# A change to a kernel

A Trainium2 kernel in raw Bass. Each change is traced through the code before it is run; then its result is given, and at the end why.

## The inputs

From the reference program:

~~~python
D_MODEL = 1024
BATCH = 1
SEQ = 128
DEPTH = 1
DEC_BATCH = 1
DEC_SEQ = 512
PAST_LEN = 128
GRID_W = 64
ROPE_BASE = 10000.0
RET_HEADS = 4
RET_DK = 128
RET_DV = 256
RET_CHUNK = 128
DIFF_HEADS = 8
DIFF_DH = 64
Q_BLOCK = 128
FFN_HIDDEN = -(-8 * D_MODEL // (3 * 256)) * 256
RET_QK_W = RET_HEADS * RET_DK
RET_V_W = RET_HEADS * RET_DV
DIFF_QK_W = DIFF_HEADS * 2 * DIFF_DH
DIFF_V_W = DIFF_HEADS * 2 * DIFF_DH
W_IN_COLS = 2 * RET_QK_W + 2 * RET_V_W + 2 * DIFF_QK_W + DIFF_V_W + 2 * D_MODEL
RMS_EPS = 1e-6
GN_EPS = 1e-5
kernel_name = "hybrid_retention_diffattn_dit_step"
~~~

The reference program's inputs, by name, type and shape:

~~~text
x_prompt: float32 [1, 128, 1024]
x_sample: float32 [1, 512, 1024]
state_ret_fwd: float32 [1, 1, 4, 128, 256]
state_ret_bwd: float32 [1, 1, 4, 128, 256]
cache_diff_k: float32 [1, 1, 128, 8, 2, 64]
cache_diff_v: float32 [1, 1, 128, 8, 128]
c: float32 [1, 1024]
c_ctx: float32 [1024]
norm1_g: float32 [1, 1024]
norm2_g: float32 [1, 1024]
w_ada: float32 [1, 1024, 6144]
b_ada: float32 [1, 6144]
w_in: float32 [1, 1024, 8192]
b_gate: float32 [1, 2048]
ret_decay_fwd: float32 [1, 4]
ret_decay_bwd: float32 [1, 4]
ret_gn_g: float32 [1, 1024]
w_ret_out: float32 [1, 1024, 1024]
diff_lambda_q1: float32 [1, 64]
diff_lambda_k1: float32 [1, 64]
diff_lambda_q2: float32 [1, 64]
diff_lambda_k2: float32 [1, 64]
diff_subln_g: float32 [1, 128]
w_diff_out: float32 [1, 1024, 1024]
w_o: float32 [1, 1024, 1024]
w_ffn_gate: float32 [1, 1024, 2816]
w_ffn_up: float32 [1, 1024, 2816]
w_ffn_down: float32 [1, 2816, 1024]
final_norm_g: float32 [1024]
~~~

## The kernel

This version passes the check below. Parts that the changes do not touch are left out, as marked.

~~~python
from contextlib import ExitStack
import numpy as np
import concourse.bass as bass
from concourse import mybir
F32 = mybir.dt.float32
F32R = mybir.dt.float32r
ACT = mybir.ActivationFunctionType
ALU = mybir.AluOpType
AX = mybir.AxisListType
P = 128
D = 1024
KT = D // P
LAT_TILES = 4
TILES = 5
LAT = LAT_TILES * P
TOK = TILES * P
HALF = TOK // 2
UC = 256
BANK = 512
RH = 4
RDV = 256
DH = 8
# ... lines 23 to 31 left out
PHASES = [("qk_r", 4, "act", "act"), ("v_r", 4, "act", "act"), ("g_r", 4, "act", "act"),
          ("gate_r", 4, "act", "act"), ("gate_d", 4, "act", "act"), ("ret_out", 4, "dve", "dve"),
          ("q_d", 4, "act", "act"), ("k_d", 4, "act", "act"), ("v_d", 4, "act", "act"),
# ... lines 35 to 37 left out
WIDE = ("v_r", "g_r", "v_d", "w_o", "down0", "down1", "down2")
WC = 2 * UC
WIDE_BANKS = ((0, 1, 2, 6, 7), (3, 4, 5, 6, 7))
def wide_ready(name, i, t):
    return (2 * WIDE.index(name) + i) * LAT_TILES + t + 1
def lay_out_phases():
    first, count, reader, before, start = {}, {}, {}, {}, {}
    unit, total = 0, {"act": 2, "dve": 2}
    last = [("act", 2), ("dve", 2)]
    for name, n, *readers in PHASES:
        first[name], count[name], reader[name] = unit, n, readers
        before[name] = list(last)
        start[name] = dict(total)
        same = readers[0] == readers[1]
        if name in WIDE:
# ... lines 53 to 55 left out
            continue
        for s in range(2):
            last[s] = (readers[s], total[readers[s]] + (2 * n - 2 + 2 * s if same else n))
        for e in set(readers):
            total[e] += 2 * n if same else n
        unit += n
    return first, count, reader, before, start
FIRST, COUNT, READER, BEFORE, START = lay_out_phases()
ADA_FIRST = {"gate_r": 0, "gate_d": 4, "ret_out": 8, "v_d": 12}
AHEAD = 1
# ... lines 66 to 72 stand in the diff
    r = READER[name]
    if r[0] == r[1]:
        return i * 4 + (START[name][r[0]] + 2 * par + j + 1)
    return i * 2 + (START[name][r[par]] + j + 1)
def unit_of(name, i, par):
# ... lines 78 to 85 stand in the diff
        ctx.enter_context(nc.sbuf_tensor("arena", [P, arena_bytes // 4], F32))
        origin = nc.sbuf_base - arena_bytes
        def at(name, kb, shape, dt=F32):
            return nc.alloc_sbuf_tensor_at(name, shape, dt, offset=origin + int(kb * KB))
        def small(name, shape, dt=F32):
            return ctx.enter_context(nc.sbuf_tensor(name, shape, dt))
        def sem(name):
            return ctx.enter_context(nc.semaphore(name))
        H, W, A, B, Y, M, S = 0, 40, 88, 128, 148, 168, 188
        h_hi = at("h_hi", H, [P, KT, TOK], F32R)
        h_lo = at("h_lo", H + 20, [P, KT, TOK], F32R)
        mod_rows = at("mod_rows", H + 24, [2, 2 * D])
        o_nat = at("o_nat", H, [P, TILES, D])
        k_out = at("k_out", H + 16, [P, D])
        probs = at("probs", H + 20, [P, 3, 2, TOK])
        mix_hi = at("mix_hi", H, [P, KT, TOK], F32R)
        mix_lo = at("mix_lo", H + 20, [P, KT, TOK], F32R)
        h2_hi = at("h2_hi", H, [P, KT, TOK], F32R)
        h2_lo = at("h2_lo", H + 20, [P, KT, TOK], F32R)
# ... lines 105 to 115 left out
        qk_r = at("qk_r", A, [P, 2 * RH, TOK])
        v_r = at("v_r", A + 20, [P, TILES, D])
        yg_hi = at("yg_hi", A, [P, KT, TOK], F32R)
        yg_lo = at("yg_lo", A + 20, [P, KT, TOK], F32R)
        qk_d = at("qk_d", A, [P, 2 * DH, TOK])
        od_hi = at("od_hi", A, [P, KT, TOK], F32R)
        od_lo = at("od_lo", A + 20, [P, KT, TOK], F32R)
        hid_hi = at("hid_hi", A, [P, KT, TOK], F32R)
        hid_lo = at("hid_lo", A + 20, [P, KT, TOK], F32R)
        rope = at("rope", B, [P, 2, LAT])
        swapped = at("swapped", B + 4, [P, 2, LAT])
        rope_tmp = at("rope_tmp", B + 8, [P, 2, LAT])
        g_r = at("g_r", B, [P, TILES, D])
        v_d = at("v_d", B, [P, TILES, D])
        gate_row = at("gate_row", B, [P, 4, D])
        fin_g = at("fin_g", B + 16, [P, D])
        ada_a = [at(f"ada_a{s}", Y + 8 * s if s < 5 else H + 8 * (s - 5), [P, KT, UC]) for s in range(8)]
        y_nat = at("y_nat", Y, [P, TILES, D])
        gate_d = at("gate_d", Y, [P, KT, TOK])
        x1 = at("x1", Y, [P, TILES, D])
        k_fb = at("k_fb", M, [P, 2, TILES, P])
        q_fb = at("q_fb", M + 5, [P, 2, LAT_TILES, P])
        state = at("state", M + 9, [P, 2, LAT_TILES, RDV])
        s_ends = at("s_ends", M + 17, [P, 2, RDV])
        mixT = at("mixT", M, [P, KT, TOK])
        diag_r = at("diag_r", M, [P, TILES, P])
        silu_g = at("silu_g", M, [P, 2, TOK])
        hid_f = at("hid_f", M + 5, [P, 2, TOK])
        gated = at("gated", M + 10, [P, 2, WC])
        junk2 = at("junk2", M + 16, [P, D])
        kc_T = at("kc_T", S, [P, DH, P])
        decay = at("decay", S + 4, [P, RH, P])
        w_q = at("w_q", S + 6, [P, 2, RH, P])
        v_cache = at("v_cache", S + 4, [P, D])
        hf = at("hf", S + 10, [P, 3, TOK])
        ada_b = [at(f"ada_b{s}", S + 4 + 4 * s, [P, KT // 2, UC]) for s in range(2)]
        ada_acc = at("ada_acc", S + 12, [P, 2, 2, UC])
        k_head = at("k_head", S + 10, [P, TOK])
        s_dec = at("s_dec", S + 12.5, [P, TILES, P])
# ... lines 155 to 162 stand in the diff
        mod = small("mod", [P, 48, 2])
        silu_c = small("silu_c", [P, KT, 2])
        sc = small("sc", [P, KT, 2])
        stats = small("stats", [P, 40])
        rstd = small("rstd", [P, 40])
        pos_col = small("pos_col", [P, 2])
        w_k = small("w_k", [P, 2, RH])
        lg = small("lg", [P, 2, RH])
        gam_c = small("gam_c", [P, 2, RH])
        lamv = small("lamv", [P, 3])
        sm = small("sm", [P, 8, 7])
        prime = small("prime", [P, 16])
        sub_gain = small("sub_gain", [P, 1])
        spare = small("spare", [P, 3])
        ones_col = small("ones_col", [P, 1])
        mean_var = stats[:, :].rearrange("p (n c) -> p n c", c=2)
        psum = ctx.enter_context(nc.psum_tensor("psum", [P, 8 * BANK], F32))
# ... lines 180 to 186 stand in the diff
        def in_halves(x):
            return x.rearrange("p (b c) -> p b c", b=2)
        def one_tile(x, n):
            return x[:, bass.ds(n, 1), :].rearrange("p a (b c) -> p (a b) c", b=2)
        def last_keys_T(n):
            return bank(3 * (n % 2) + 1, P, P)
        w_landed = [sem(f"w_landed{s}") for s in range(2)]
        w_hi_done, w_lo_done = sem("w_hi_done"), sem("w_lo_done")
        mm_done = sem("mm_done")
        freed = {"act": sem("freed_act"), "dve": sem("freed_dve")}
# ... lines 197 to 201 left out
        r_ctx_out, vd_stored, k_stored, stored = sem("r_ctx_out"), sem("vd_stored"), sem("k_stored"), sem("stored")
# ... lines 203 to 224 left out
        at_s, at_max, at_e = sem("at_s"), sem("at_max"), sem("at_e")
        at_r, at_f, at_w, at_a, at_T, at_aT, at_o = (sem(n) for n in ("at_r", "at_f", "at_w", "at_a", "at_T", "at_aT", "at_o"))
        at_oc, at_oe, at_shared = sem("at_oc"), sem("at_oe"), sem("at_shared")
        at_av = sem("at_av")
# ... lines 229 to 242 left out
        def pe_wait_unit(pe, name, i, par):
            r, val = BEFORE[name][par]
            pe.wait_ge(freed[r], val)
# ... lines 246 to 254 left out
        def pe_ada_sums(pe, name, i, par):
            pe.wait_ge(ada_step, i * 32 + (16 * (ADA_FIRST[name] + par) + 32))
            return sums_over_partitions(pe, par, bank(4 * par + 3, 4, HALF))
        def pe_T_unit(pe, name, i, par, hi, lo, split=None):
            for j in range(2):
                cs = slice(j * P, (j + 1) * P)
                for k in range(KT):
                    if split and par == 0 and j == 0:
                        pe.wait_ge(split[0], split[1] + k + 1)
                    for n, (w, x) in enumerate(((w_lo[par], hi), (w_hi[par], lo), (w_hi[par], hi))):
                        for h in range(2):
                            last = pe.matmul(bank(4 * par + 2 * j + h, HALF), w[:, k, cs],
# ... lines 267 to 273 left out
        def pe_wide(pe, name, hi, lo, kt=KT, split=None):
            r, half = READER[name][0], kt // 2
            def wait_free(i, t):
                if i == 0 and t in (0, LAT_TILES - 1):
                    e, val = BEFORE[name][t // (LAT_TILES - 1)]
                    pe.wait_ge(freed[e], val)
                if i == 1 and t >= LAT_TILES - 1:
# ... lines 281 to 283 left out
            def products(i, par, t, kk):
                k, ts = par * half + kk, slice(t * P, (t + 1) * P)
                for n, (w, x) in enumerate(((w_lo[par], hi), (w_hi[par], lo), (w_hi[par], hi))):
                    last = pe.matmul(bank(WIDE_BANKS[i][t]), x[:, k, ts], wide(w, kk),
                                     start=(k == 0 and n == 0), stop=(k == kt - 1 and n == 2))
                return last
            for i in range(COUNT[name] // 2):
                for par in range(2):
# ... lines 292 to 299 left out
                    else:
                        for t in range(TILES):
# ... lines 302 to 307 left out
                            if par == 1 and t < LAT_TILES:
                                last.then_inc(wide_done, 1)
                    if name in ADA_FIRST:
# ... lines 311 to 313 left out
                        last = sums_over_partitions(pe, par, bank(ada_wide_bank(i, par), 4))
# ... lines 315 to 317 left out
        def wait_tile(engine, name, i, t):
            if t < LAT_TILES:
# ... lines 320 to 327 left out
        def pe_to_T(pe, which, src, diagonals=None):
# ... lines 329 to 333 left out
            for k in range(KT):
# ... lines 335 to 337 left out
                for t in range(TILES):
                    out, x = bank(b + t // 4, P, (t % 4) * P), src[:, t, k * P:(k + 1) * P]
# ... lines 340 to 343 left out
        def in_pair(k):
            return psum[:, 2 * (k % 4) * BANK:2 * (k % 4) * BANK + TOK]
        def modulated(which, shift, k, c, cs):
            return hf[:, k % 3, cs], in_pair(k)[:, cs], sc[:, k, c:c + 1], mod[:, shift + k, c:c + 1]
        def act_to_T_shifted(act, which, hi, shift):
            q = n2t[which]
            def modulate(k):
# ... lines 351 to 353 left out
                out, x, scale, bias = modulated(which, shift, k, 1, slice(LAT, TOK))
                act.activation(out, x, ACT.Identity, scale=scale, bias=bias).then_inc(q["f"], 1)
# ... lines 356 to 363 left out
        def dve_to_T_shifted(dve, which, hi, lo, shift):
            q = n2t[which]
            dve.wait_ge(q["scale"], 1)
            for k in range(KT + 2):
                if k < KT:
# ... lines 369 to 371 left out
                    out, x, scale, bias = modulated(which, shift, k, 0, slice(0, LAT))
                    dve.tensor_scalar(out, x, scale, bias, ALU.mult, ALU.add).then_inc(q["f2"], 1)
# ... lines 374 to 382 left out
        def dve_to_T(dve, which, hi, lo, scale):
            q = n2t[which]
            for k in range(KT):
                dve.wait_ge(q["hi"], k + 1)
                dve.scalar_tensor_tensor(lo[:, k, :], in_pair(k), scale(k), hi[:, k, :].bitcast(F32),
                                         ALU.mult, ALU.subtract).then_inc(q["lo"], 1)
# ... lines 389 to 401 left out
        def _(sp):
# ... lines 403 to 405 left out
            sp.dma_start(x_nat[:, 0:LAT_TILES, :], a["x_sample"][0].rearrange("(t p) c -> p t c", p=P)).then_inc(ld_x, 16)
            sp.dma_start(x_nat[:, LAT_TILES, :], a["x_prompt"][0]).then_inc(ld_x, 16)
# ... lines 408 to 419 left out
            def stream(name, sources):
                with sp.Fori(0, COUNT[name] // 2) as i:
                    for s, (view, col, stride, kt) in enumerate(sources):
                        c = sp.snap(i * stride + col)
                        sp.wait_ge(w_lo_done, unit_of(name, i, s) - 1)
                        sp.dma_start(w_raw[s][:, 0:kt, :], view[:, 0:kt, bass.ds(c, UC)]).then_inc(w_landed[s], 16)
            def columns(view, col, kt=KT):
                return [(view, col, 2 * UC, kt), (view, col + UC, 2 * UC, kt)]
            def stream_wide(name, view, col, kt=KT):
                half = kt // 2
                for i in range(COUNT[name] // 2):
                    for s in range(2):
                        sp.wait_ge(w_lo_done, unit_of(name, i, s) - 1)
                        c = col + i * WC
# ... lines 434 to 444 left out
            stream_wide("v_d", w_in, 5120)
# ... lines 446 to 451 left out
            for t in range(TILES):
                sp.wait_ge(y_done, t + 1)
                dst = o["y_prompt"][0] if t == LAT_TILES else o["y_sample"][0, t * P:(t + 1) * P, :]
# ... lines 455 to 457 left out
            sp.wait_ge(k_stored, 16)
            sp.wait_ge(r_ctx_out, RH * 32)
        @block.gpsimd
        def _(pool):
# ... lines 462 to 477 left out
            def swap_halves(name, qk, size, first, tile0, i, par):
                pool.wait_ge(freed["act"], freed_after(name, i, par, 1))
                pool.wait_ge(rope_done, i * 2 + (first + par + AHEAD))
                tile = i * 4 + (tile0 + 2 * par)
                for r in range(0, P, size):
                    f = r + size if (r // size) % 2 == 0 else r - size
                    pool.dma_start(swapped[r:r + size, :, :], qk[f:f + size, bass.ds(tile, 2), 0:LAT]).then_inc(rope_in, 16)
# ... lines 485 to 492 left out
            def weigh_queries(h):
                q = qk_r[:, bass.ds(h, 1), 0:LAT].rearrange("p a (c i) -> p (a c) i", i=P)
                for n in range(2):
                    w = w_q[:, n, bass.ds(h, 1), :].to_broadcast([P, LAT_TILES, P])
                    pool.tensor_tensor(q_fb[:, n, :, :], q, w, ALU.mult).then_inc(r_q, 1)
            def place_ends():
                for n, c in enumerate((0, LAT_TILES - 1)):
# ... lines 500 to 519 left out
            load_ada("v_d", 0, 0)
            for name, first, tile0 in (("q_d", 4, 0), ("k_d", 8, DH)):
                with pool.Fori(0, 2) as i:
                    for par in range(2):
                        swap_halves(name, qk_d, P // 4, first, tile0, i, par)
            for i, par in ((0, 1), (1, 0), (1, 1)):
                load_ada("v_d", i, par)
            pool.wait_ge(ada_step, 16 * 17)
            pool.dma_start(v_cache[:, :], a["cache_diff_v"][0, 0].rearrange("p h e -> p (h e)")).then_inc(ld_vc, 16)
            pool.wait_ge(freed["act"], START["diff_out"]["act"])
            pool.dma_start(o["new_diff_v"][0, 0].rearrange("p h e -> p (h e)"), v_d[:, LAT_TILES, :]).then_inc(vd_stored, 16)
            pool.wait_ge(k_copied, 1)
# ... lines 532 to 541 stand in the diff
            pool.dma_start(o["gate_vec"].rearrange("g c (m p) -> (g c m) p", p=P), gate_T[:, :]).then_inc(gate_sent, 16)
            pool.wait_ge(gate_sent, 16)
            pool.wait_ge(vd_stored, 16)
            pool.wait_ge(at_oe, QT)
            pool.dma_start(gate_row[:, :, :], o["gate_vec"].rearrange("g c n -> (g c) n").partition_broadcast(P)).then_inc(gate_row_in, 16)
            pool.wait_ge(mix_sum, KT)
            pool.dma_start(x1[:, 0:LAT_TILES, :], a["x_sample"][0].rearrange("(t p) c -> p t c", p=P)).then_inc(ld_x1, 16)
            pool.dma_start(x1[:, LAT_TILES, :], a["x_prompt"][0]).then_inc(ld_x1, 16)
            pool.dma_start(fin_g[:, :], a["final_norm_g"].partition_broadcast(P)).then_inc(ld_fin, 16)
        @block.tensor
        def _(pe):
            pe.wait_ge(ld_ident, 16)
            pe.wait_ge(ld_rows, 8 * 16)
            pe.transpose(bank(6, ROWS), rows[0:ROWS, :], ident[0:ROWS, 0:ROWS]).then_inc(rows_T, 1)
            pe.wait_ge(ld_kc, 16)
            for h in range(DH):
                last = pe.transpose(bank(4 + h // 4, P, (h % 4) * P), k_cache[:, h * P:(h + 1) * P], ident[:, :])
# ... lines 559 to 561 left out
            def mod_columns(group, start, stop):
                pe.wait_ge(ada_row, group)
                for m in range(start, stop):
                    last = pe.transpose(bank(7, 2, 2 * m), mod_rows[0:2, m * P:(m + 1) * P], ident[0:2, 0:2])
                last.then_inc(ada_cols, 1)
            pe.wait_ge(freed["act"], 2)
            for n in range(6):
                if n == 5:
                    mod_columns(1, 0, 8)
                    pe.wait_ge(ada_pre, 32)
                    for m in range(2):
                        sums_over_partitions(pe, m, bank(7, 4, 2 * (12 + 2 * m)))
# ... lines 574 to 586 left out
            def chunk(c):
                return slice(c * P, (c + 1) * P)
            def keys_and_scores(h):
                pe.wait_ge(r_k, h + 1)
                for c in range(TILES):
                    last = pe.transpose(bank(c // 4, P, (c % 4) * P), k_head[:, chunk(c)], ident[:, :])
                last.then_inc(r_kT, 1)
                for c in range(TILES):
                    q = qk_r[:, bass.ds(h, 1), chunk(c)].rearrange("p a i -> p (a i)")
                    last = pe.matmul(bank(2 + c // 4, P, (c % 4) * P), k_head[:, chunk(c)], q, start=True, stop=True)
                last.then_inc(r_s, 1)
            def states_and_outputs(h, next_too):
# ... lines 599 to 601 left out
                for s in range(4):
# ... lines 603 to 605 left out
                    pe.matmul(bank(4 + s % 2, RDV), k_fb[:, 0, f, :], v_chunk(f), start=True, stop=True)
                    pe.matmul(bank(4 + s % 2, RDV, RDV), k_fb[:, 1, b, :], v_chunk(b), start=True, stop=True).then_inc(r_kv, 1)
# ... lines 608 to 611 left out
                for p_, c in enumerate(OUT_ORDER):
                    pe.wait_ge(r_y, h * TILES + (AHEAD + max(0, p_ - 1)))
                    out = bank(6 + p_ % 2, RDV)
                    if c < LAT_TILES:
                        pe.wait_ge(r_state, h * 3 + (2 if c in (1, 2) else 3))
                        if c in (0, LAT_TILES - 1):
# ... lines 618 to 620 left out
                    pe.matmul(out, s_dec[:, c, :], v_chunk(c), start=(c == LAT_TILES), stop=True).then_inc(r_out, 1)
# ... lines 622 to 634 left out
            pe_dense(pe, "gate_d", pe_T_unit, h_hi, h_lo)
            pe_dense(pe, "ret_out", pe_T_unit, yg_hi, yg_lo, split=(n2t["yg"]["lo"], 0))
            pe_dense(pe, "q_d", pe_T_unit, h_hi, h_lo)
            pe_dense(pe, "k_d", pe_T_unit, h_hi, h_lo)
            pe_wide(pe, "v_d", h_hi, h_lo)
            pe.wait_ge(freed["act"], START["diff_out"]["act"])
            pe.wait_ge(rope_done, 12 + AHEAD)
            for h in range(DH):
                last = pe.transpose(bank(6 + h // 4, P, (h % 4) * P), qk_d[:, DH + h, LAT:TOK], ident[:, :])
            last.then_inc(k_ps, 1)
# ... lines 645 to 674 stand in the diff
                    if c == (DVE_KEYS // P if full else 0):
                        pe.wait_ge(at_a, n + 1)
                    if c == LAT_TILES and n + 2 < QT:
                        pe.wait_ge(at_e, 2 * (n + 2) + 2)
                    out = last_keys_T(n) if c == LAT_TILES else bank(6, P, c * P)
# ... lines 680 to 694 stand in the diff
                if 0 <= slot - 3 < QT:
                    weights_T(slot - 3)
                if 0 <= slot - 4:
                    outputs(slot - 4)
                if slot + 1 < QT:
                    scores(slot + 1)
            pe.wait_ge(at_oe, QT)
            pe.wait_ge(gate_cols_set, 2)
            pe.transpose(psum[0:4 * KT, 6 * BANK:6 * BANK + P], gate_cols[:, :, :, :].rearrange("p g c m -> p (g c m)"),
                         ident[:, :]).then_inc(gate_T_ps, 1)
            pe.wait_ge(norm["normo"]["scaled"], TILES)
            pe.wait_ge(gate_T_set, 1)
            pe_to_T(pe, "od", o_nat)
# ... lines 708 to 719 left out
        def _(act):
# ... lines 721 to 726 left out
            act.activation(cols[:, :], bank(6, ROWS), ACT.Copy).then_inc(cols_ready, 1)
            for n, row in enumerate((ROW_C, ROW_CCTX)):
                act.activation(silu_c[:, :, n], bank(6, KT, row), ACT.Silu).then_inc(freed["act"], 1)
            def sums(which, src, waste):
                for t in range(TILES):
                    if t:
                        act.wait_ge(norm[which]["sums"], t)
                    act.activation(waste[:, :], src[:, t, :], ACT.Square, accum_out=stats[:, t:t + 1]).then_inc(norm[which]["sums"], 1)
            def block_sums(which, name, done0):
                def evacuate(i):
                    for t in range(TILES):
                        act.wait_ge(x1_done, done0 + TILES * i + t + 1 + AHEAD)
                        act.wait_ge(norm[which]["sums"], i * TILES + t + AHEAD)
                        act.activation(junk2[:, 0:WC], x1[:, t, i * WC:(i + 1) * WC], ACT.Square,
                                       accum_out=stats[:, t * 2 + i:t * 2 + i + 1]).then_inc(norm[which]["sums"], 1)
# ... lines 742 to 749 left out
            act.activation(kc_T[:, :, :].rearrange("p a b -> p (a b)"), psum[:, 4 * BANK:6 * BANK], ACT.Copy).then_inc(kc_done, 1)
            act.wait_ge(setup_v, 1)
            act.activation(w_k[:, :, :], gam_c[:, :, :], ACT.Exp, scale=-1.0).then_inc(setup_a, 1)
            act.wait_ge(setup_v, 2)
            act.activation(stats[:, 8:16], gam_c[:, :, :].rearrange("p a b -> p (a b)"), ACT.Ln).then_inc(setup_a, 1)
            act.wait_ge(setup_v, 4)
            act.activation(lamv[:, 0:2], lamv[:, 0:2], ACT.Exp).then_inc(setup_a, 1)
            act.activation(gam_c[:, :, :], lg[:, :, :], ACT.Exp, scale=float(P)).then_inc(setup_a, 1)
            act.wait_ge(setup_v, 6)
            act.activation(w_k[:, :, :], w_k[:, :, :], ACT.Exp).then_inc(setup_a, 1)
            act.activation(decay[:, :, :], decay[:, :, :], ACT.Exp).then_inc(setup_a, 1)
            for n in range(2):
                for h in range(RH):
                    act.activation(w_q[:, n, h, :], row_pos[:, n, :], ACT.Exp, scale=lg[:, n, h:h + 1]).then_inc(setup_a, 1)
# ... lines 764 to 776 left out
            def dense_wide(name, evacuate, peel=False):
                groups = COUNT[name] // 2
                for i in range(groups):
# ... lines 780 to 782 left out
                    if name in ADA_FIRST:
                        act.wait_ge(mm_done, 2 * unit_of(name, i, 0) + 2 + AHEAD)
                        copy_ada(name, i, 0, bank(ada_wide_bank(i, 0), 4)).then_inc(ada_copied, 1)
# ... lines 786 to 788 left out
            def copy_ada(name, i, par, sums=None):
                if sums is None:
                    sums = bank(4 * par + 3, 4, HALF)
# ... lines 792 to 800 left out
            def copy_N(name, dst, func, after=0):
                def evacuate(i):
                    if after:
                        act.wait_ge(rope_done, after + AHEAD)
                    for t in range(TILES):
                        wait_tile(act, name, i, t)
                        if name in ADA_FIRST and t == LAT_TILES:
                            copy_ada(name, i, 1, bank(ada_wide_bank(i, 1), 4)).then_inc(ada_copied, 1)
                        act.activation(dst[:, t, i * WC:(i + 1) * WC], bank(WIDE_BANKS[i][t]), func).then_inc(freed["act"], 1)
# ... lines 810 to 816 left out
            def weigh_keys(h):
                act.wait_ge(r_kT, h + 1)
                for n in range(2):
                    act.activation(k_fb[:, n, :, :].rearrange("p a b -> p (a b)"), psum[:, 0:TOK], ACT.Copy,
                                   scale=w_k[:, n, bass.ds(h, 1)]).then_inc(r_kfb, 1)
            def store_and_evacuate(h, next_too):
# ... lines 823 to 826 left out
                act.activation(kv_ctx[:, :], bank(5), ACT.Copy).then_inc(r_ctx, 1)
# ... lines 828 to 833 left out
                for p_, c in enumerate(OUT_ORDER):
                    act.wait_ge(r_out, h * TILES + (p_ + 1))
                    act.activation(y_nat[:, c, bass.ds(h * RDV, RDV)], bank(6 + p_ % 2, RDV), ACT.Copy).then_inc(r_y, 1)
# ... lines 837 to 846 left out
            def normalize_head(h):
                for t in range(TILES):
                    n, y = h * TILES + t, y_nat[:, t, bass.ds(h * RDV, RDV)]
                    act.activation(y, y, ACT.Identity, scale=rstd[:, bass.ds(n, 1)],
                                   bias=rstd[:, bass.ds(n + RH * TILES, 1)]).then_inc(y_norm, 1)
            def gate(name, dst, col0):
                def evacuate(i, par):
                    if name == "gate_r":
                        normalize_head(i * 2 + par)
                    for j in range(2):
# ... lines 857 to 860 left out
                        act.activation(one_tile(dst, tile), T_tile(4 * par + 2 * j), ACT.Sigmoid,
                                       bias=cols[:, bass.ds(tile + (ROW_BGATE + col0), 1)]).then_inc(freed["act"], 1)
# ... lines 863 to 865 left out
            act_to_T(act, "yg", yg_hi, gn_gain)
            dense("gate_d", gate("gate_d", gate_d, KT))
            dense("ret_out", lambda i, par: None)
            dense("q_d", copy_T("q_d", qk_d, 0, DHD ** -0.5))
            dense("k_d", copy_T("k_d", qk_d, DH, 1.0))
            dense_wide("v_d", copy_N("v_d", v_d, ACT.Copy, after=12))
            act.wait_ge(r_ctx_out, RH * 32)
            act.wait_ge(k_ps, 1)
            act.activation(k_out[:, :], psum[:, 6 * BANK:8 * BANK], ACT.Copy).then_inc(k_copied, 1)
            def exp(n):
# ... lines 876 to 885 stand in the diff
                if n >= 3:
                    act.wait_ge(at_o, n - 2)
                if size == TOK:
                    act.activation(aT[:, n % 3, LAT_TILES, :], last_keys_T(n), ACT.Copy)
                    size = LAT
                act.activation(aT[:, n % 3, :, :].rearrange("p a b -> p (a b)")[:, 0:size], bank(6, size), ACT.Copy).then_inc(at_aT, 1)
            set_table(ACT.Exp)
            for slot in range(QT + 3):
                if slot >= 3:
                    evacuate_T(slot - 3)
                if slot < QT:
                    exp(slot)
                if slot == QT:
                    set_table(ACT.Sqrt)
            root("normo", DH * TILES)
            act.wait_ge(gate_T_ps, 1)
            act.activation(gate_T[:, :], psum[0:4 * KT, 6 * BANK:6 * BANK + P], ACT.Copy).then_inc(gate_T_set, 1)
# ... lines 903 to 937 left out
        def _(dve):
# ... lines 939 to 943 left out
            def ada_terms(k, slot, w, done, before):
                for c in range(2):
                    acc, x = ada_acc[:, slot, c, :], silu_c[:, k, c:c + 1]
                    if k == 0:
                        last = dve.tensor_scalar(acc, w, x, None, ALU.mult)
                    else:
                        dve.wait_ge(done, before + (2 * k + c - 1))
                        last = dve.scalar_tensor_tensor(acc, w, x, acc, ALU.mult, ALU.add)
                    last.then_inc(done, 1)
            flat = lambda x: x[:, :, :].rearrange("p a b -> p (a b)")
            def total_of_blocks(which):
                dve.wait_ge(norm[which]["sums"], 2 * TILES + AHEAD)
                link(dve.reduce_sum(stats[:, 20:20 + TILES], stats[:, 0:2 * TILES].rearrange("p (t u) -> p t u", u=2), axis=AX.X))
            def mean(which, n, scale, eps, first=0):
                dve.tensor_scalar(rstd[:, 0:n], stats[:, first:first + n], scale, eps, ALU.mult, ALU.add).then_inc(norm[which]["mean"], 1)
            def inverse(which, n):
                dve.wait_ge(norm[which]["root"], 1)
                link(dve.reciprocal(rstd[:, 0:n], rstd[:, 0:n]))
# ... lines 962 to 965 left out
            link(dve.tensor_scalar(gam_c[:, :, :], lg[:, :, :], -1.0, None, ALU.mult))
            dve.tensor_tensor(gam_c[:, :, :], lg[:, :, :], gam_c[:, :, :], ALU.max).then_inc(setup_v, 1)
            link(dve.tensor_tensor(lam_mul[:, :, :], lam_in[:, 0:2, :], lam_in[:, 2:4, :], ALU.mult))
            link(dve.reduce_sum(lamv[:, 0:2], lam_mul[:, :, :], axis=AX.X))
# ... lines 970 to 972 left out
            for t in range(TILES):
                dve.tensor_scalar(x_nat[:, t, :], x_nat[:, t, :], rstd[:, t:t + 1], None, ALU.mult).then_inc(norm["norm1"]["scaled"], 1)
            y, u, t0, t1, log1p = flat(w_k), flat(gam_c), stats[:, 16:24], stats[:, 24:32], stats[:, 8:16]
            dve.wait_ge(setup_a, 1)
            dve.tensor_scalar(u, y, 1.0, None, ALU.add).then_inc(setup_v, 1)
            dve.wait_ge(setup_v, 2)
            link(dve.tensor_scalar(t0, u, -1.0, None, ALU.add))
            link(dve.tensor_tensor(t0, y, t0, ALU.subtract))
            link(dve.reciprocal(t1, u))
            link(dve.tensor_tensor(t0, t0, t1, ALU.mult))
            dve.wait_ge(setup_a, 2)
            link(dve.tensor_tensor(log1p, log1p, t0, ALU.add))
# ... lines 985 to 988 left out
            for n in range(2):
                last = dve.tensor_scalar(w_k[:, n, :], lg[:, n, :], pos_col[:, n:n + 1], None, ALU.mult)
            last.then_inc(setup_v, 1)
            for h in range(RH):
                last = dve.tensor_scalar(decay[:, h, :], dist[:, 0, :], lg[:, 0, h:h + 1], None, ALU.mult)
            link(last)
            for h in range(RH):
                last = dve.scalar_tensor_tensor(decay[:, h, :], dist[:, 1, :], lg[:, 1, h:h + 1], decay[:, h, :], ALU.mult, ALU.add)
            last.then_inc(setup_v, 1)
            dve.wait_ge(setup_a, 3)
            link(dve.tensor_tensor(lamv[:, 2:3], lamv[:, 1:2], lamv[:, 0:1], ALU.subtract))
            link(dve.tensor_scalar(lamv[:, 2:3], lamv[:, 2:3], -LAM_INIT, None, ALU.add))
            dve.wait_ge(setup_a, 6)
            dve.tensor_scalar(w_k[:, :, :], w_k[:, :, :], P ** -0.5, None, ALU.mult).then_inc(setup_v, 1)
            dve.tensor_scalar(decay[:, :, :], decay[:, :, :], P ** -0.5, None, ALU.mult).then_inc(setup_v, 1)
# ... lines 1004 to 1011 left out
            for n, m in enumerate((SHIFT1, SCALE1)):
                last = dve.tensor_tensor(mod[:, m:m + KT, :], bank(7, 2 * KT, 2 * m).rearrange("p (m s) -> p m s", s=2),
                                         cols[:, ROW_BADA + m:ROW_BADA + m + KT].unsqueeze(2).to_broadcast([P, KT, 2]), ALU.add)
                last.then_inc(freed["dve"], 1)
            dve.wait_ge(freed["dve"], 2)
            dve.tensor_scalar(sub_gain[:, :], cols[:, ROW_SUBLN:ROW_SUBLN + 1], 1.0 - LAM_INIT, None, ALU.mult).then_inc(sub_ready, 1)
            def scales(which, m, gain):
                dve.wait_ge(dve_step, steps[0])
                (dve.scalar_tensor_tensor(sc[:, :, :], mod[:, m:m + KT, :], 1.0,
                                              cols[:, gain:gain + KT].unsqueeze(2).to_broadcast([P, KT, 2]), ALU.add, ALU.mult)
# ... lines 1022 to 1038 left out
            def dense_wide(name, evacuate):
                groups = COUNT[name] // 2
                for i in range(groups):
                    for par in range(2):
                        if not (name == "down2" and i == groups - 1 and par == 1):
                            dve_split(dve, unit_of(name, i, par) + 1, 1 - par)
                        if name == "v_d" and not (i == groups - 1 and par == 1):
                            ada_partial(name, i + par, 1 - par)
                    evacuate(i)
            def rotate(name, qk, first, tile0, swaps, before):
                def evacuate(i, par):
                    x = qk[:, bass.ds(i * 4 + (tile0 + 2 * par), 2), 0:LAT]
                    dve.wait_ge(freed["act"], freed_after(name, i, par, 1))
                    dve.wait_ge(rope_done, i * 2 + (first + par + AHEAD))
                    dve.tensor_tensor(rope_tmp[:, :, :], x, rope[:, 0:1, :].to_broadcast([P, 2, LAT]), ALU.mult).then_inc(rope_mul, 1)
                    dve.wait_ge(rope_in, i * (32 * swaps) + (before + 16 * swaps * (par + 1)))
                    dve.tensor_tensor(swapped[:, :, :], swapped[:, :, :], rope[:, 1:2, :].to_broadcast([P, 2, LAT]), ALU.mult).then_inc(rope_mul, 1)
                    dve.wait_ge(rope_mul, i * 4 + (2 * (first + par) + 2))
                    dve.tensor_tensor(x, rope_tmp[:, :, :], swapped[:, :, :], ALU.add).then_inc(rope_done, 1)
# ... lines 1058 to 1063 left out
            with dve.Fori(0, RH) as h:
                dve.wait_ge(r_s0, h * 32 + 32)
                for s in range(3):
# ... lines 1067 to 1069 left out
                    for n, (c_to, c_from) in enumerate(((s + 1, s), (2 - s, 3 - s))):
                        last = dve.scalar_tensor_tensor(state[:, n, c_to, :], state[:, n, c_from, :] if s else s_ends[:, n, :],
                                                        gam_c[:, n, bass.ds(h, 1)], bank(4 + s % 2, RDV, n * RDV), ALU.mult, ALU.add)
                    last.then_inc(r_state, 1)
                    if s == 1:
                        dve.wait_ge(r_s, h + 1)
                        dve.tensor_tensor(s_dec[:, :, :], psum[:, 2 * BANK:2 * BANK + TOK].rearrange("p (c i) -> p c i", i=P),
                                          decay[:, bass.ds(h, 1), :].to_broadcast([P, TILES, P]), ALU.mult).then_inc(r_dec, 1)
# ... lines 1078 to 1087 left out
            dve.tensor_scalar(rstd[:, 0:n], mean_var[:, :, 1], GN_EPS, None, ALU.add).then_inc(norm["normy"]["mean"], 1)
            inverse("normy", n)
            dve.scalar_tensor_tensor(rstd[:, n:2 * n], mean_var[:, :, 0], -1.0, rstd[:, 0:n], ALU.mult, ALU.mult).then_inc(norm["normy"]["scaled"], 1)
            def gate_head(i, par):
                hs = bass.ds((i * 2 + par) * RDV, RDV)
                dve.wait_ge(y_norm, (i * 2 + par) * TILES + TILES)
                dve.tensor_tensor(y_nat[:, :, hs], y_nat[:, :, hs], g_r[:, :, hs], ALU.mult).then_inc(y_gated, 1)
# ... lines 1095 to 1098 left out
            def gated_ret(i, par):
                for j in range(2):
                    dve.wait_ge(mm_done, ready("ret_out", i, par, j))
                    if j == 1:
                        dve.tensor_copy(mod[:, bass.ds(i * 4 + (GATE1 + 2 * (ADA_FIRST["ret_out"] + par)), 2), :],
                                        bank(4 * par + 3, 4, HALF).rearrange("p (m s) -> p m s", s=2))
                    x = one_tile(mixT, i * 4 + (2 * par + j))
                    dve.tensor_tensor(x, T_tile(4 * par + 2 * j), x, ALU.mult).then_inc(freed["dve"], 1)
            dense("ret_out", gated_ret)
            ada_partial("v_d", 0, 0)
            dve.wait_ge(ld_rope, 32)
            dense("q_d", rotate("q_d", qk_d, 4, 0, 4, 128))
            dense("k_d", rotate("k_d", qk_d, 8, DH, 4, 128 + 256))
            dense_wide("v_d", nothing)
            dve.wait_ge(freed["act"], START["diff_out"]["act"])
            dve.wait_ge(freed["dve"], START["diff_out"]["dve"])
            link(dve.tensor_tensor(mod[:, GATE1:, :], mod[:, GATE1:, :],
                                   cols[:, ROW_BADA + GATE1:ROW_BADA + 48].unsqueeze(2).to_broadcast([P, 32, 2]), ALU.add))
            for g, m in enumerate((GATE1, GATE2)):
                dve.tensor_copy(gate_cols[:, g, :, :], mod[:, m:m + KT, :].rearrange("p m c -> p c m")).then_inc(gate_cols_set, 1)
# ... lines 1119 to 1147 stand in the diff
                if 0 <= slot - 4:
                    evacuate_o(slot - 4)
                if slot + 1 < QT:
                    maximum(slot + 1)
            dve.wait_ge(at_oe, QT)
            mean("normo", DH * TILES, 1.0 / P, RMS_EPS)
            inverse("normo", DH * TILES)
            r = rstd[:, :].rearrange("p (h t) -> p h t", t=TILES)
            for t in range(TILES):
                x = o_nat[:, t, :].rearrange("p (h e) -> p h e", e=P)
                dve.tensor_tensor(x, x, r[:, :, t:t + 1].to_broadcast([P, DH, P]), ALU.mult).then_inc(norm["normo"]["scaled"], 1)
            dve_to_T(dve, "od", od_hi, od_lo, subln_gain)
            def mixed(i, par):
                for j in range(2):
# ... lines 1162 to 1164 left out
                    dve.tensor_tensor(g, T_tile(4 * par + 2 * j), g, ALU.mult).then_inc(freed["dve"], 1)
                    dve.wait_ge(freed["dve"], freed_after("diff_out", i, par, j))
                    dve.tensor_tensor(x, x, g, ALU.add).then_inc(mix_sum, 1)
# ... lines 1168 to 1173 left out
            def residual(name, g, done0):
                def evacuate(i):
                    cs = slice(i * WC, (i + 1) * WC)
                    for t in range(TILES):
# ... lines 1178 to 1181 left out
                        dve.tensor_tensor(gated[:, n % 2, :], bank(WIDE_BANKS[i][t]), gate_row[:, 2 * g + t // LAT_TILES, cs],
                                          ALU.mult).then_inc(freed["dve"], 1)
                        dve.wait_ge(freed["dve"], START[name]["dve"] + TILES * i + t + 1)
                        dve.tensor_tensor(x1[:, t, cs], x1[:, t, cs], gated[:, n % 2, :], ALU.add).then_inc(x1_done, 1)
# ... lines 1186 to 1190 left out
            mean("norm2", TILES, 1.0 / D, RMS_EPS, first=20)
            inverse("norm2", TILES)
            for t in range(TILES):
                dve.tensor_scalar(diag_r[:, t, :], ident[:, :], rstd[:, t:t + 1], None, ALU.mult).then_inc(norm["norm2"]["scaled"], 1)
            dve_to_T_shifted(dve, "h2", h2_hi, h2_lo, SHIFT2)
            def hidden(third):
                name = f"up{third}"
                base = sum(COUNT[f"up{n}"] for n in range(third))
                def evacuate(i, par):
                    if par == 0:
                        return
                    for j in range(2):
# ... lines 1203 to 1205 left out
                        dve.tensor_tensor(in_halves(hid_f[:, j, :]), T_tile(4 + 2 * j), in_halves(silu_g[:, j, :]),
                                          ALU.mult).then_inc(freed["dve"], 1)
# ... lines 1208 to 1218 left out
            mean("normf", TILES, 1.0 / D, RMS_EPS, first=20)
            inverse("normf", TILES)
            dve.wait_ge(ld_fin, 16)
            for t in range(TILES):
                dve.scalar_tensor_tensor(x1[:, t, :], x1[:, t, :], rstd[:, t:t + 1], fin_g[:, :], ALU.mult, ALU.mult).then_inc(y_done, 1)
def shape_constants():
    f = np.float32
    pos_r, pos_c = np.repeat(np.arange(LAT // GRID_W), GRID_W), np.tile(np.arange(GRID_W), LAT // GRID_W)
    def rotary(d):
        n = d // 4
        inv = (10000.0 ** (-np.arange(n) / n)).astype(f)
        ang = np.concatenate([pos_r[:, None].astype(f) * inv, pos_c[:, None].astype(f) * inv], axis=-1)
# ... lines 1231 to 1235 left out
    return {"const_ident": np.eye(P, dtype=f), "const_rope_ret": rotary(P), "const_rope_diff": rotary(DHD),
            "const_dist": np.stack([np.maximum(gap, 0), np.maximum(-gap, 0)]).astype(f),
            "const_row_pos": np.stack([i + 1, P - i]).astype(f),
            "const_pos_col": np.stack([P - 1 - i, i], axis=1).astype(f)}
OUTPUTS = (("y_prompt", (1, P, D)), ("y_sample", (1, LAT, D)), ("new_ret_fwd", (1, 1, RH, P, RDV)),
           ("new_ret_bwd", (1, 1, RH, P, RDV)), ("new_diff_k", (1, 1, P, DH, 2, DHD)),
           ("new_diff_v", (1, 1, P, DH, 2 * DHD)))
# ... lines 1243 to 1257 left out
~~~

## The check

Each version is built for the chip and then run in the instruction-level simulator with its race detector on. The run must end, and the outputs must be finite and agree with the reference within bounds. A version can fail by a data race, a semaphore race, a deadlock, NaN or inf, wrong values, a read of memory that it has not written, or a refusal by the build. The simulator fills memory that was never written with NaN and refuses most reads of bytes that still belong to an earlier tile.

## Change 1, to the kernel above

~~~diff
--- before.py
+++ after.py
@@ -66,7 +66,9 @@
 SETUP_ACT, SETUP_DVE = 14, 8
 SHIFT1, SCALE1, GATE1, SHIFT2, SCALE2, GATE2 = (KT * n for n in range(6))
 SHIFTED = ("h", "h2")
-QT = DH * TILES
+GROUPS = 2
+PER_GROUP = DH // GROUPS
+QT = GROUPS + DH * LAT_TILES
 DVE_KEYS = P
 OUT_ORDER = (4, 1, 2, 0, 3)
 def freed_after(name, i, par, j):
@@ -78,8 +80,12 @@
     return i * 2 + (FIRST[name] + par)
 def ready(name, i, par, j):
     return i * 4 + (2 * FIRST[name] + 2 * par + j + 1 + AHEAD)
+def is_long(n):
+    return n >= GROUPS
 def keys_of(n):
-    return TOK if n % TILES < LAT_TILES else P
+    return TOK if is_long(n) else PER_GROUP * P
+def head_and_tile(n):
+    return (n - GROUPS) // LAT_TILES, (n - GROUPS) % LAT_TILES
 def build(nc, a, o):
     with ExitStack() as ctx:
         arena_bytes = 205 * KB + 512
@@ -155,8 +161,9 @@
         kv_ctx = at("kv_ctx", S + 15, [P, 2 * RDV])
         bn6 = at("bn6", S + 17, [P, RH * TILES, 6])
         gate_cols = at("gate_cols", S + 9.5, [P, 2, 2, KT])
+        sm_group = at("sm_group", S + 9.75, [P, GROUPS, 7 * PER_GROUP])
         gate_T = at("gate_T", S + 9, [4 * KT, P])
-        junk_o = at("junk_o", S + 8, [P, P])
+        junk_o = at("junk_o", H + 36, [P, PER_GROUP, P])
         aT = at("aT", S + 10, [P, 3, TILES, P])
         ident = small("ident", [P, P])
         cols = small("cols", [P, ROWS])
@@ -180,7 +187,7 @@
         def bank(b, n=BANK, at_=0):
             return psum[:, b * BANK + at_:b * BANK + at_ + n]
         def scores_at(n, m):
-            first = 3 * (n % 2) * BANK + m * (896 if n % TILES < LAT_TILES else 2 * BANK)
+            first = 3 * (n % 2) * BANK + m * (896 if is_long(n) else 2 * BANK)
             return psum[:, first:first + keys_of(n)]
         def T_tile(b):
             return psum[:, b * BANK:(b + 2) * BANK].rearrange("p (b c) -> p b c", b=2)[:, :, 0:HALF]
@@ -532,10 +539,15 @@
             pool.dma_start(o["new_diff_k"][0, 0].rearrange("p h m d -> p (h m d)"), k_out[:, :]).then_inc(k_stored, 16)
             for n in range(QT):
                 size = keys_of(n)
-                first = DVE_KEYS if size == TOK else 0
+                first = DVE_KEYS if is_long(n) else 0
                 p0, p1 = probs[:, n % 3, 0, first:size], probs[:, n % 3, 1, first:size]
                 pool.wait_ge(at_f, n + 1)
-                pool.tensor_scalar(p1, p1, sm[:, n % 8, 6:7], None, ALU.mult).then_inc(at_w, 1)
+                if is_long(n):
+                    pool.tensor_scalar(p1, p1, sm[:, n % 8, 6:7], None, ALU.mult).then_inc(at_w, 1)
+                else:
+                    by_head = p1.rearrange("p (h k) -> p h k", k=P)
+                    f = sm_group[:, n, 6 * PER_GROUP:7 * PER_GROUP].unsqueeze(2).to_broadcast([P, PER_GROUP, P])
+                    pool.tensor_tensor(by_head, by_head, f, ALU.mult).then_inc(at_w, 1)
                 pool.wait_ge(at_w, n + 1)
                 pool.tensor_tensor(p0, p0, p1, ALU.add).then_inc(at_a, 1)
             pool.wait_ge(gate_T_set, 1)
@@ -645,30 +657,31 @@
             pe.wait_ge(ld_vc, 16)
             pe.wait_ge(kc_done, 1)
             def scores(n):
-                h, t = n // TILES, n % TILES
                 b0 = 3 * (n % 2)
                 if n >= 2:
                     pe.wait_ge(at_e, 2 * n - 2)
                 if n >= 4:
                     pe.wait_ge(at_aT, n - 3)
                 m0, m1 = slice(0, DHD), slice(DHD, P)
-                q = slice(t * P, (t + 1) * P)
-                k = DH + h
-                if t < LAT_TILES:
+                if is_long(n):
+                    h, t = head_and_tile(n)
+                    q, k = slice(t * P, (t + 1) * P), DH + h
                     pe.matmul(bank(b0 + 1, P), qk_d[m0, h, q], kc_T[m0, h, :], start=True, stop=True).then_inc(at_shared, 1)
                     pe.matmul(bank(b0 + 2, LAT - P), qk_d[m1, h, q], qk_d[m1, k, P:LAT], start=True, stop=True)
                     pe.matmul(bank(b0), qk_d[m0, h, q], qk_d[m0, k, 0:LAT], start=True, stop=True)
                     pe.matmul(bank(b0 + 2, P, LAT - P), qk_d[m1, h, q], kc_T[m1, h, :], start=True, stop=True)
-                    pe.wait_ge(at_shared, n - h + 1)
+                    pe.wait_ge(at_shared, n - GROUPS + 1)
                     last = pe.matmul(bank(b0 + 1, P, LAT - P), qk_d[m1, h, q], qk_d[m1, k, 0:P], start=True, stop=True)
                 else:
-                    pe.matmul(bank(b0, P), qk_d[m0, h, q], qk_d[m0, k, LAT:TOK], start=True, stop=True)
-                    last = pe.matmul(bank(b0 + 2, P), qk_d[m1, h, q], qk_d[m1, k, LAT:TOK], start=True, stop=True)
+                    for j in range(PER_GROUP):
+                        h = n * PER_GROUP + j
+                        pe.matmul(bank(b0, P, j * P), qk_d[m0, h, LAT:TOK], qk_d[m0, DH + h, LAT:TOK], start=True, stop=True)
+                        last = pe.matmul(bank(b0 + 2, P, j * P), qk_d[m1, h, LAT:TOK], qk_d[m1, DH + h, LAT:TOK], start=True, stop=True)
                 last.then_inc(at_s, 1)
             def weights_T(n):
-                full = keys_of(n) == TOK
+                full = is_long(n)
                 if full:
-                    pe.wait_ge(at_av, n - n // TILES + 1)
+                    pe.wait_ge(at_av, n - GROUPS + 1)
                 if n >= 1:
                     pe.wait_ge(at_aT, n)
                 for c in range(keys_of(n) // P):
@@ -680,15 +693,19 @@
                     last = pe.transpose(out, probs[:, n % 3, 0, c * P:(c + 1) * P], ident[:, :])
                 last.then_inc(at_T, 1)
             def outputs(n):
-                h, t = n // TILES, n % TILES
                 pe.wait_ge(at_aT, n + 1)
                 if n >= 1:
                     pe.wait_ge(at_oe, n)
-                hs = slice(h * P, (h + 1) * P)
-                chunks = keys_of(n) // P
-                for c in range(chunks):
-                    val = v_d[:, LAT_TILES, hs] if t == LAT_TILES else v_d[:, c, hs] if c < LAT_TILES else v_cache[:, hs]
-                    last = pe.matmul(bank(7, P), aT[:, n % 3, c, :], val, start=(c == 0), stop=(c == chunks - 1))
+                if is_long(n):
+                    h, t = head_and_tile(n)
+                    hs = slice(h * P, (h + 1) * P)
+                    for c in range(TILES):
+                        val = v_d[:, c, hs] if c < LAT_TILES else v_cache[:, hs]
+                        last = pe.matmul(bank(7, P), aT[:, n % 3, c, :], val, start=(c == 0), stop=(c == LAT_TILES))
+                else:
+                    for j in range(PER_GROUP):
+                        h = n * PER_GROUP + j
+                        last = pe.matmul(bank(7, P, j * P), aT[:, n % 3, j, :], v_d[:, LAT_TILES, h * P:(h + 1) * P], start=True, stop=True)
                 last.then_inc(at_o, 1)
             pe.wait_ge(k_copied, 1)
             for slot in range(-1, QT + 4):
@@ -876,10 +893,16 @@
                 if n >= 3:
                     act.wait_ge(at_T, n - 2)
                 act.wait_ge(at_max, n + 1)
-                size = keys_of(n)
                 for m in range(2):
-                    act.activation(probs[:, n % 3, m, 0:size], scores_at(n, m), ACT.Exp, bias=sm[:, n % 8, m:m + 1],
-                                   accum_out=sm[:, n % 8, 2 + m:3 + m]).then_inc(at_e, 1)
+                    if is_long(n):
+                        act.activation(probs[:, n % 3, m, :], scores_at(n, m), ACT.Exp, bias=sm[:, n % 8, m:m + 1],
+                                       accum_out=sm[:, n % 8, 2 + m:3 + m]).then_inc(at_e, 1)
+                        continue
+                    for j in range(PER_GROUP):
+                        at_, col = m * PER_GROUP + j, slice(j * P, (j + 1) * P)
+                        last = act.activation(probs[:, n % 3, m, col], scores_at(n, m)[:, col], ACT.Exp, bias=sm_group[:, n, at_:at_ + 1],
+                                              accum_out=sm_group[:, n, 2 * PER_GROUP + at_:2 * PER_GROUP + at_ + 1])
+                    last.then_inc(at_e, 1)
             def evacuate_T(n):
                 size = keys_of(n)
                 act.wait_ge(at_T, n + 1)
@@ -1119,29 +1142,52 @@
             scales("h2", SCALE2, ROW_G2)
             def maximum(n):
                 dve.wait_ge(at_s, n + 1)
-                at_, apart = 3 * (n % 2) * BANK, (896 if n % TILES < LAT_TILES else 2 * BANK)
+                at_, apart = 3 * (n % 2) * BANK, (896 if is_long(n) else 2 * BANK)
                 both = psum[:, at_:at_ + 2 * apart].rearrange("p (m k) -> p m k", m=2)[:, :, 0:keys_of(n)]
-                dve.reduce_max(sm[:, n % 8, 0:2], both, axis=AX.X, negate=True).then_inc(at_max, 1)
+                out = sm[:, n % 8, 0:2]
+                if not is_long(n):
+                    both = both.rearrange("p m (h k) -> p m h k", k=P)
+                    out = sm_group[:, n, 0:2 * PER_GROUP].rearrange("p (m h) -> p m h", m=2)
+                dve.reduce_max(out, both, axis=AX.X, negate=True).then_inc(at_max, 1)
             def factor(n):
+                dve.wait_ge(at_e, 2 * n + 2)
+                if not is_long(n):
+                    g = PER_GROUP
+                    dve.reciprocal(sm_group[:, n, 4 * g:6 * g], sm_group[:, n, 2 * g:4 * g]).then_inc(at_r, 1)
+                    dve.wait_ge(at_r, n + 1)
+                    dve.scalar_tensor_tensor(sm_group[:, n, 6 * g:7 * g], sm_group[:, n, 5 * g:6 * g], lamv[:, 2:3],
+                                             sm_group[:, n, 2 * g:3 * g], ALU.mult, ALU.mult).then_inc(at_f, 1)
+                    return
                 v = sm[:, n % 8, :]
-                dve.wait_ge(at_e, 2 * n + 2)
                 dve.reciprocal(v[:, 4:6], v[:, 2:4]).then_inc(at_r, 1)
                 dve.wait_ge(at_r, n + 1)
                 dve.tensor_scalar(v[:, 6:7], v[:, 5:6], v[:, 2:3], lamv[:, 2:3], ALU.mult, ALU.mult).then_inc(at_f, 1)
-                if keys_of(n) == TOK:
-                    p0, p1 = probs[:, n % 3, 0, 0:DVE_KEYS], probs[:, n % 3, 1, 0:DVE_KEYS]
-                    dve.wait_ge(at_f, n + 1)
-                    dve.scalar_tensor_tensor(p0, p1, v[:, 6:7], p0, ALU.mult, ALU.add).then_inc(at_av, 1)
+                p0, p1 = probs[:, n % 3, 0, 0:DVE_KEYS], probs[:, n % 3, 1, 0:DVE_KEYS]
+                dve.wait_ge(at_f, n + 1)
+                dve.scalar_tensor_tensor(p0, p1, v[:, 6:7], p0, ALU.mult, ALU.add).then_inc(at_av, 1)
             def evacuate_o(n):
-                h, t = n // TILES, n % TILES
-                x, r0, out = bank(7, P), sm[:, n % 8, 4:5], o_nat[:, t, h * P:(h + 1) * P]
-                if t == LAT_TILES:
-                    dve.wait_ge(k_stored, 16)
                 dve.wait_ge(at_o, n + 1)
-                dve.tensor_scalar(out, x, r0, None, ALU.mult).then_inc(at_oc, 1)
+                if is_long(n):
+                    h, t = head_and_tile(n)
+                    x, r0, out = bank(7, P), sm[:, n % 8, 4:5], o_nat[:, t, h * P:(h + 1) * P]
+                    dve.tensor_scalar(out, x, r0, None, ALU.mult).then_inc(at_oc, 1)
+                    dve.wait_ge(at_oc, n + 1)
+                    dve.scalar_tensor_tensor(junk_o[:, 0, :], x, r0, out, ALU.mult, ALU.mult,
+                                             accum_out=stats[:, h * TILES + t:h * TILES + t + 1]).then_inc(at_oe, 1)
+                    return
+                g = PER_GROUP
+                hs = slice(n * g * P, (n + 1) * g * P)
+                dve.wait_ge(k_stored, 16)
+                dve.tensor_tensor(o_nat[:, LAT_TILES, hs].rearrange("p (h e) -> p h e", e=P),
+                                  bank(7, g * P).rearrange("p (h e) -> p h e", e=P),
+                                  sm_group[:, n, 4 * g:5 * g].unsqueeze(2).to_broadcast([P, g, P]), ALU.mult).then_inc(at_oc, 1)
                 dve.wait_ge(at_oc, n + 1)
-                dve.scalar_tensor_tensor(junk_o[:, :], x, r0, out, ALU.mult, ALU.mult,
-                                         accum_out=stats[:, n:n + 1]).then_inc(at_oe, 1)
+                for j in range(g):
+                    h = n * g + j
+                    last = dve.scalar_tensor_tensor(junk_o[:, j, :], bank(7, P, j * P), sm_group[:, n, 4 * g + j:4 * g + j + 1],
+                                                    o_nat[:, LAT_TILES, h * P:(h + 1) * P], ALU.mult, ALU.mult,
+                                                    accum_out=stats[:, h * TILES + LAT_TILES:h * TILES + LAT_TILES + 1])
+                last.then_inc(at_oe, 1)
             for slot in range(-1, QT + 4):
                 if 0 <= slot - 1 < QT:
                     factor(slot - 1)
~~~

### Trace

1. The diff, in order.
- Constants: `GROUPS = 2`, `PER_GROUP = 4`, `QT = 2 + 8*4 = 34` (was 40). `is_long(n)` is n >= 2, and short items have 512 keys. `head_and_tile` maps n = 2..33 to (0,0)..(7,3).
- Arena: new `sm_group` at S+9.75; `junk_o` moves to H+36 and becomes [P, 4, P].
- `scores_at`: only the test changes.
- Pool: short items scale `p1` with `tensor_tensor` and a broadcast factor.
- - PE: `scores` and `outputs` get a four-head short branch (banks b0, b0+2 and 7), and a short item in `weights_T` fills bank 6 through `keys_of(n)`; the `at_shared` and `at_av` targets change.
- ACT: the short `exp` is eight activations with one `at_e` per map.
- DVE: `maximum`, `factor` and `evacuate_o` get short branches; `k_stored` is awaited at n = 0 and 1.

2. Bytes of `sm_group`. It is 2*28*4 = 224 bytes, S+9984 to S+10208. `gate_T` is S+9216..9728, `gate_cols` S+9728..9856, and `aT` starts at S+10240. None of them overlaps. Earlier tenants are `w_q` (S+6..10 KB) and `ada_b1` (S+8..12 KB). `ada_terms` on DVE consumes the latter, and DVE makes the first new write in `maximum(0)`. That comes after the `freed` waits and the `gate_cols` writes into the same old buffer. Each loaded block was consumed by DVE before then; the lines of `ada_partial` are left out. Pool's reads of `w_q` belong to the much earlier retention phase.

3. Bytes of `junk_o`: 2048, from H+36 to H+38 KB. `probs` is 3*2*640*4 = 15360 bytes, H+20 to H+35. `o_nat` ends at H+20, and W begins at H+40. The old tenant is `h_lo`, last read by the `v_d` matmuls; DVE's first junk write follows `dve.wait_ge(at_o, 1)`, which PE raises after them. `mix_lo` comes later, behind `at_oe >= QT`. Lines 105 to 115, with more arena tensors, are left out.

4. Does the score layout match its readers? For n = 0, b0 = 0: map 0 goes to bank 0 columns j*128, map 1 to bank 2. `scores_at(0, 1)` starts at 1024, which is bank 2, 512 wide. For n = 1 it is banks 3 and 5; the slice in `maximum` runs 1536..3584, inside 4096, and `[:, :, 0:512]` keeps banks 3 and 5. The view [P,2,4,128] reduced over X gives eight values, ordered (m h); `exp` reads bias `m*4 + j`. They agree.

5. Row tiles in PSUM. The Trainium skill's PSUM page warns that different row tiles may not write one bank at once. In the short branch `m0` (partitions 0-63) writes only b0 and `m1` (64-127) only b0+2. In a long item the two meet in b0+1, and the second waits `at_shared >= n - GROUPS + 1`. For n = 2 that is 1, for n = 3 it is 2, for n = 33 it is 32; one increment comes per long item, so each target needs that item's own. Repeated `start=True` in one bank clears bits, not data, and every short matmul is a complete sum, so nothing is lost.

6. Bank reuse. `scores(2)` rewrites banks 0..2 after `at_e >= 2`. Does 2 really mean all eight activations of item 0? `last.then_inc` sits inside the m loop after four, so two increments come per item, and the ACT queue is strict FIFO. `scores(4)` needs `at_aT >= 1`; `scores(6)` needs 3, covering `last_keys_T(2)` in bank 1. `weights_T(2)` writes bank 1 only after `at_e >= 10`, when `exp(4)` has read it.

7. Softmax columns, g = 4: negative maxima 0..7, sums 8..15 (2g + m*4 + j), reciprocals 16..23, factor 24..27. The factor is cols 20..23 (1/s1) * `lamv` * cols 8..11 (s0), as in the long form v5*v2*lam. `dve.wait_ge(at_e, 2n+2)` orders the sums and `at_r >= n+1` the reciprocal. Both tensor inputs start at partition 0.

8. Pool. `f` is [P,4] made [P,4,128] with step 0; `weigh_queries` already does such a broadcast. It is SBUF only. `at_f >= n+1` precedes it, and `at_w >= n+1` separates the multiply from the add. In short items DVE touches no `probs`, so `first = 0` covers all 512 keys. `weights_T` waits `at_a >= n+1` at c = 0.

9. `at_av` is now raised once per long item. Item 2 waits for 1, item 33 for 32. Its wait on `at_f` remains in the long branch.

10. Reuse of `probs`. `exp(3)` overwrites slot 0 after `at_T >= 1`; that transpose followed `at_a >= 1`. Columns 512..639 are first written by `exp(2)`, `exp(3)`, `exp(4)` for slots 2, 0, 1. Short items read only 0..511, so no unwritten bytes are read.

11. Transposes and outputs. Short chunks c = 0..3 fill bank 6; `evacuate_T` takes size 512, skips the TOK case, and fills `aT` chunks 0..3. Chunk j holds head n*4+j. `outputs` multiplies it by `v_d[:, LAT_TILES, h*P:(h+1)*P]` into bank 7 at j*128, which fills 512 columns exactly. `outputs(n)` waits `at_oe >= n`, so `outputs(2)` follows both short evacuations. Banks 6 and 7 also held the k transposes; `pe.wait_ge(k_copied, 1)` precedes the loop.

12. Early inputs. Item 0 needs prompt columns of `qk_d` heads 0..3 and 8..11, not one head. PE passed `freed["act"] >= START["diff_out"]["act"]`, which covers all ACT copies of q, k and v. Prompt columns are not rotated.

13. `evacuate_o` short. One PSUM tensor input, one SBUF broadcast of cols 16..19, SBUF output: legal. Output tile 4 (H+16..20) overlaps `k_out`, and `k_stored >= 16` now stands in both short items before the write; full 16 means the store has completed. Could this stall in a cycle? Pool issues that store before its attention loop, needing only `k_copied`, so no. The `at_oc >= n+1` wait guards the re-read of `o_nat`.

14. Statistics. Long items write column h*5+t, short ones h*5+4; together 8*4 + 8 = 40 columns, matching `"p (h t) -> p h t"`. The accumulated value is (x*r0)*out, the square wanted. The four junk slices are distinct.

15. Loop ends. PE and DVE slots run -1..37: `outputs(33)` and `evacuate_o(33)` fall at slot 37. ACT slots run to 36, so `evacuate_T(33)` is reached. In a middle slot 10: PE does T(7), O(6), S(11); ACT does T(7), exp(10); DVE does factor(9), O(6), max(11). T(7) waits on `exp(9)`, of ACT's slot 9, and `at_a >= 8`, fed by factor(7) of DVE's slot 8. exp(10) needs max(10), of DVE's slot 9. No cycle appears. `sm[n % 8]` is rewritten by max(n+8) at slot n+7, three slots after `evacuate_o(n)`; between them `evacuate_o(n+1)` waits `at_o >= n + 2`, which PE raises after `at_oe >= n + 1`.

16. Weighing. No fault was found. The riskiest new accesses are `sm_group` inside the old `ada_b1`, closed by the waits that DVE, its last consumer, passes before `maximum(0)`, the one on `freed["act"]` among them, and the early write over `k_out`, closed by `dve.wait_ge(k_stored, 16)`. What remains open is hidden arena tenants near H+36 and the builder's view of the four-dimensional reduction. The forecast is a pass.

Verdict before the run: it passes the check (chance of passing: 87 in 100).

### Result

The version passed the check. It also gave the right result on a Trainium2 chip.

## Why change 1 passed

A near version failed with a data race:

~~~text
RaceCondition: Single-core race (core 0)
WRITE(junk_o_125) without proper synchronization with prior op WRITE(junk_o_125) which is DVE instruction #534, but this WRITE is only synchronized with DVE instructions through #533.
[cut]
~~~

From that version to this one:

~~~diff
--- before.py
+++ after.py
@@ -162,7 +162,7 @@
         bn6 = at("bn6", S + 17, [P, RH * TILES, 6])
         gate_cols = at("gate_cols", S + 9.5, [P, 2, 2, KT])
+        sm_group = at("sm_group", S + 9.75, [P, GROUPS, 7 * PER_GROUP])
         gate_T = at("gate_T", S + 9, [4 * KT, P])
-        sm_group = at("sm_group", S + 9.75, [P, GROUPS, 7 * PER_GROUP])
-        junk_o = at("junk_o", S + 8, [P, P])
+        junk_o = at("junk_o", H + 36, [P, PER_GROUP, P])
         aT = at("aT", S + 10, [P, 3, TILES, P])
         ident = small("ident", [P, P])
@@ -1173,5 +1173,5 @@
                     dve.tensor_scalar(out, x, r0, None, ALU.mult).then_inc(at_oc, 1)
                     dve.wait_ge(at_oc, n + 1)
-                    dve.scalar_tensor_tensor(junk_o[:, :], x, r0, out, ALU.mult, ALU.mult,
+                    dve.scalar_tensor_tensor(junk_o[:, 0, :], x, r0, out, ALU.mult, ALU.mult,
                                              accum_out=stats[:, h * TILES + t:h * TILES + t + 1]).then_inc(at_oe, 1)
                     return
@@ -1185,5 +1185,5 @@
                 for j in range(g):
                     h = n * g + j
-                    last = dve.scalar_tensor_tensor(junk_o[:, :], bank(7, P, j * P), sm_group[:, n, 4 * g + j:4 * g + j + 1],
+                    last = dve.scalar_tensor_tensor(junk_o[:, j, :], bank(7, P, j * P), sm_group[:, n, 4 * g + j:4 * g + j + 1],
                                                     o_nat[:, LAT_TILES, h * P:(h + 1) * P], ALU.mult, ALU.mult,
                                                     accum_out=stats[:, h * TILES + LAT_TILES:h * TILES + LAT_TILES + 1])
~~~

The place most likely to break is the short branch of `evacuate_o`. It issues four `scalar_tensor_tensor` in a row, with no wait between them, and only `last.then_inc(at_oe, 1)` signals. The writes hold because `junk_o` is `[P, PER_GROUP, P]` and each goes to its own `junk_o[:, j, :]`. The `accum_out` columns `h * TILES + LAT_TILES` differ too.

In the near version all four wrote the single `junk_o[:, :]`. The message names a write to `junk_o_125` against prior write #534, synchronized only through #533. Likely #533 is the `tensor_tensor` covered by `dve.wait_ge(at_oc, n + 1)`, #534 the j = 0 write and the racing write j = 1; the printed text does not name the second instruction.

The deciding rule comes from the message: issue order on DVE does not order two writes of the same bytes.

Reuse across items is ordered: `outputs(n)` waits `at_oe >= n`, and `evacuate_o(n)` waits `at_o >= n + 1`. That chain, plus `at_oc`, protected the old kernel's single buffer, with one junk write per item.

Four slices take 2048 bytes. At S+8 they would cover `gate_T`, `gate_cols` and all of `sm_group`; H+36 to H+38 lies past `probs`, which ends at H+35.

The trace in hindsight. The forecast was right. Step 14 decided it with "The four junk slices are distinct", but in one clause: it never says that the four writes have no wait between them, nor tests slice 0 against the previous item. Step 16 ranks `sm_group` and `k_out` as riskiest and leaves this write out.



Steps 2, 3 and 12 rest partly on left-out lines: `ada_partial`, the arena tensors near H+36, and the ACT copies behind `START`. The pass settles for the simulator the two doubts of step 16: hidden tenants near H+36, and the builder's view of the four-dimensional reduction.

To carry over. When one instruction per item becomes a loop of several on VectorE, check every output of the loop, including a scratch result that nobody reads: each trip needs its own bytes, or a wait or an explicit drain that covers the earlier trip on the same bytes.
